# A change to a kernel

A Trainium2 kernel in raw Bass. Each change is traced through the code before it is run; then its result is given, and at the end why.

## The inputs

From the reference program:

~~~python
D_MODEL = 1024
BATCH = 1
SEQ = 1024
DEPTH = 1
GRID_W = 64
NORM_EPS = 1e-6
NEG_INF = -1e30
HY_D = D_MODEL // 4
HY_EMB = 33
HY_BANDS = (HY_EMB - 1) // 2
HY_FFN = 64
HY_MIN_DECAY = math.log(1e-2) / 1.5
HY_MAX_DECAY = math.log(1e-2) / 0.3
RW_N = 64
RW_D = D_MODEL // 2
RW_H = RW_D // RW_N
RW_W_LORA = 64
RW_A_LORA = 64
RW_G_LORA = 128
RW_GN_EPS = 64e-5
NA_HD = 64
NA_D = D_MODEL // 4
NA_H = NA_D // NA_HD
NA_KR = 8
NA_KC = 16
MIX_D = HY_D + RW_D + NA_D
IN_SIZES = (3 * HY_D, 3 * RW_D, RW_G_LORA, 2 * RW_W_LORA, 2 * RW_A_LORA, 3 * NA_D)
IN_D = sum(IN_SIZES)
MOE_GROUPS = 4
MOE_PER_GROUP = 8
MOE_EXPERTS = MOE_GROUPS * MOE_PER_GROUP
MOE_TOPK = 2
MOE_FF = 512
MOE_BLOCK = 256
kernel_name = 'hybrid_hyena_rwkv7_natten_hmoe_encoder'
~~~

The reference program's inputs, by name, type and shape:

~~~text
x: float32 [1, 1024, 1024]
norm1_g: float32 [1, 1024]
w_in: float32 [1, 1024, 3456]
hy_conv_w: float32 [1, 3, 768]
hy_conv_b: float32 [1, 768]
hy_w1: float32 [1, 33, 64]
hy_b1: float32 [1, 64]
hy_w2: float32 [1, 64, 64]
hy_b2: float32 [1, 64]
hy_w3: float32 [1, 64, 64]
hy_b3: float32 [1, 64]
hy_wout: float32 [1, 64, 512]
hy_freq: float32 [1, 64]
hy_skip: float32 [1, 256]
rw_mu: float32 [1, 3, 2, 512]
rw_w0: float32 [1, 2, 512]
rw_w2: float32 [1, 2, 64, 512]
rw_a0: float32 [1, 2, 512]
rw_a2: float32 [1, 2, 64, 512]
rw_kk: float32 [1, 512]
rw_ka: float32 [1, 512]
rw_rk: float32 [1, 8, 64]
rw_g2: float32 [1, 128, 512]
rw_ln_w: float32 [1, 512]
rw_ln_b: float32 [1, 512]
na_rpb: float32 [1, 4, 15, 31]
w_out: float32 [1, 1024, 1024]
norm2_g: float32 [1, 1024]
moe_wg: float32 [1, 1024, 4]
moe_bg: float32 [1, 4]
moe_we: float32 [1, 1024, 32]
moe_be: float32 [1, 32]
moe_w1: float32 [1, 32, 1024, 512]
moe_w3: float32 [1, 32, 1024, 512]
moe_w2: float32 [1, 32, 512, 1024]
norm_f_g: float32 [1024]
~~~

## The kernel

This version passes the check below. Parts that the changes do not touch are left out, as marked.

~~~python
import math
import numpy as np
import concourse.bass as bass
from concourse import mybir
from contextlib import ExitStack, contextmanager
class Memory:
    pass
F32 = mybir.dt.float32
F32R = mybir.dt.float32r
I32 = mybir.dt.int32
U32 = mybir.dt.uint32
ALU = mybir.AluOpType
# ... lines 13 to 15 left out
P = 128
D = 1024
L = 1024
KD = D // P
NT = L // P
HALF = 512
# ... lines 22 to 24 left out
T_HY, T_R, T_K, T_V = 0, 6, 10, 14
T_G, T_W, T_A, T_Q, T_NK, T_NV = 18, 19, 20, 21, 23, 25
# ... lines 27 to 31 left out
def bcast(ap, n, at=1):
    shape = list(ap.shape)
    shape.insert(at, n)
    return ap.unsqueeze(at).to_broadcast(shape)
def split_matmul(e, out, lhs, rhs, first, last):
    for n, (a, b) in enumerate(((0, 0), (0, 1), (1, 0))):
        m = e.matmul(out, lhs[a], rhs[b], start=first and n == 0, stop=last and n == 2)
# ... lines 39 to 42 left out
PAIRS = RW_D // P
CH = 64
# ... lines 45 to 51 stand in the diff
ORDER = [T_W, T_A, T_G]
for _p in range(PAIRS):
    ORDER += [T_R + _p, T_K + _p, T_V + _p]
ORDER += [T_HY + _c for _c in range(6)] + [T_NV, T_NV + 1, T_Q, T_Q + 1, T_NK, T_NK + 1]
LATE = 21
def front(nc, A, S, sem):
    ctx = ExitStack()
    with ctx:
        sb = lambda n, s, t=F32: ctx.enter_context(nc.sbuf_tensor(n, s, t))
        ps = lambda n, s: ctx.enter_context(nc.psum_tensor(n, s, F32))
        xt = [S.proj[:, t, :] for t in (T_R + 1, T_R + 2, T_K + 1, T_K + 2, T_V + 1, T_Q, T_Q + 1, T_NK)]
        junk, gb = S.proj[:, T_NK + 1, :], S.proj[:, T_NV, :]
# ... lines 64 to 68 left out
        bank = [ps(f"a_b{j}", [P, HALF]) for j in range(8)]
# ... lines 70 to 73 left out
        both = lambda i: max(full(i, 0), full(i, 1))
# ... lines 75 to 110 left out
        ep2, en2, ea2, a2 = ([halves[:, 2 * n + j, :] for j in range(2)] for n in range(4))
# ... lines 112 to 124 left out
        a_out, b_out, r_out, k_out = (sem(f"r_{n}_out") for n in ("a", "b", "r", "k"))
        v_out = [sem(f"r_v_out{j}") for j in range(2)]
        unit_done, rest_done = sem("r_unit"), sem("r_rest")
        span = lambda u: (u // 2, u % 2 * HF)
        pcol = lambda pair, c: par[:, pair, c:c + 1]
        with nc.Block() as block:
            @block.sync
            def _(e):
                e.dma_start(S.ident[:, :], A["ident"]).then_inc(g_in, 16)
                e.dma_start(gb, A["norm1_g"].to_broadcast([P, D])).then_inc(g_in, 16)
# ... lines 135 to 145 left out
                    e.dma_start(raw(i), A["w_in"][ORDER[i]]).then_inc(w_in[i % 4], 16)
                def store(u, d, slot, of, out):
# ... lines 148 to 153 stand in the diff
                        store(u, d, OP_V, vv[u % 2], v_out[u % 2])
                    if u % 2 == 1 and u + 1 < UNITS:
                        e.wait_ge(gate_full, u + 1)
                        e.dma_start(lw[:, :, :], A["rw_lora"][u // 2 + 1]).then_inc(lora, 16)
                def others(u):
# ... lines 159 to 161 left out
                    for d in range(2):
                        e.wait_ge(ra_done, 2 * u + d + 1)
                        if d == 0:
                            store(u, d, OP_A, ea2[d], a_out)
                        else:
                            p, at = span(u)
                            for c in range(2):
# ... lines 169 to 177 stand in the diff
                        load(t // 2 - 1)
                for to, of in ((pos, "hy_pos"), (w1, "hy_w1"), (w2, "hy_w2"), (w3, "hy_w3"), (fb, "hy_fb"), (wout, "hy_wout")):
                    e.dma_start(to, A[of]).then_inc(fil_in, 16)
# ... lines 181 to 188 left out
                for g in range(2 * CT):
                    if g % 2 == 0 and g // 2 + 3 < CT:
                        load(g // 2 + 3)
                    if g == G0 + 2:
                        e.wait_ge(combined, NT)
                        for n, of in enumerate((fsum, fdif)):
                            e.dma_start(S.filter[:, n, :, :], of).then_inc(f_stored, 16)
# ... lines 196 to 203 left out
                for n, of in enumerate((S.fsum, S.fdif)):
                    e.dma_start(of, S.filter[:, n, :, :]).then_inc(f_back, 16)
                e.wait_ge(f_back, 32)
                e.wait_ge(cu_in, 16)
                for out in v_out:
                    e.wait_ge(out, 16 * UNITS)
            @block.tensor
            def _(e):
# ... lines 212 to 253 left out
                def lora_in(u, s):
                    p, at = span(u)
# ... lines 256 to 265 left out
                def squares_and_gate(u):
                    p, at = span(u)
# ... lines 268 to 276 left out
                    e.matmul(gated[:, :], lw[:, 2, :], S.proj[:, T_G, at:at + HF], start=True, stop=True).then_inc(gate_full, 1)
# ... lines 278 to 288 left out
                def turn_signal(n):
                    c, h = n // 2, n % 2
                    if n == 0:
                        e.wait_ge(bon_free, UNITS)
                        e.wait_ge(gate_free, UNITS)
# ... lines 294 to 332 left out
            def _(e):
# ... lines 334 to 345 left out
                def high(i):
# ... lines 347 to 349 left out
                    e.activation(wh[i % 2][:, :, :], raw(i), ACT.Copy).then_inc(w_high, 1)
                def keep(i):
                    if i == LATE:
                        e.wait_ge(rest_done, UNITS)
                    if i == LATE + 1:
                        e.wait_ge(v_out[0], 16 * UNITS)
                        e.wait_ge(v_out[1], 16 * UNITS)
# ... lines 357 to 363 left out
                    else:
# ... lines 365 to 367 left out
                        e.activation(S.proj[:, t, 0:HALF], pp[i % 2][0][:, :], ACT.Copy).then_inc(kept_a, 1)
                def middle(u):
                    p, at = span(u)
# ... lines 371 to 377 left out
                    e.activation(rr, S.proj[:, T_R + p, at:at + HF], ACT.Identity, scale=pcol(p, C_MID)).then_inc(mid_r, 1)
                    if u >= 1:
                        e.wait_ge(kk_free, u)
                    e.activation(kk, S.proj[:, T_K + p, at:at + HF], ACT.Identity, scale=pcol(p, C_MID + 1)).then_inc(mid_k, 1)
# ... lines 382 to 384 left out
                    e.activation(vv[u % 2], S.proj[:, T_V + p, at:at + HF], ACT.Identity, scale=pcol(p, C_MID + 2)).then_inc(mid_v, 1)
                def sigmoids(u, s):
                    p, at = span(u)
# ... lines 388 to 394 stand in the diff
                    e.wait_ge(shifted, 3 * u + 2)
# ... lines 396 to 398 left out
                def key_scales(u):
                    p, at = span(u)
                    e.drain()
                    for d in range(2):
                        e.activation(kd2[d], a2[d], ACT.Identity, scale=pcol(p, C_KA), bias=pcol(p, C_KA1)).then_inc(kaff, 1)
# ... lines 404 to 411 stand in the diff
                    e.activation(en2[0], x2[0], ACT.Exp, scale=c)
# ... lines 413 to 415 left out
                    e.activation(en2[1], sg2[1], ACT.Exp, scale=c)
# ... lines 417 to 420 left out
                def gate_copy(u):
                    e.wait_ge(gate_full, u + 1)
                    e.drain()
                    e.activation(x2[1], gated[:, :], ACT.Copy).then_inc(gate_done, 1)
                def gate_out(u):
                    p, at = span(u)
                    if u + 1 < UNITS:
                        e.wait_ge(shifted, 3 * u + 4)
                    e.activation(S.proj[:, T_R + p, at:at + HF], gated[:, :], ACT.Copy, scale=pcol(p, C_LNW)).then_inc(gate_free, 1)
                def scaled_signal(n):
# ... lines 431 to 433 left out
                    if n in (2, 3):
# ... lines 435 to 441 stand in the diff
                    square_x(t)
# ... lines 443 to 501 left out
            def _(e):
# ... lines 503 to 522 left out
                def keep(i):
                    t = ORDER[i]
                    if i == LATE + 1:
                        e.wait_ge(v_out[0], 16 * UNITS)
                        e.wait_ge(v_out[1], 16 * UNITS)
# ... lines 528 to 548 left out
                def filter_taps(t):
# ... lines 550 to 553 left out
                    e.tensor_tensor(fl[b][:, :, :], pf[b][:, :].rearrange("p (d c) -> p d c", d=2),
                                    bcast(window[:, t, :], 2), ALU.mult).then_inc(windowed, 1)
# ... lines 556 to 576 left out
                def shifts(u):
                    p, at = span(u)
                    e.drain()
                    for o, t, c, ready in ((rr, T_R, MU_R, mid_r), (kk, T_K, MU_K, mid_k), (vv[u % 2], T_V, MU_V, mid_v)):
                        u_t = S.proj[:, t + p, :]
                        first, last = (1 if at == 0 else 0), (HF - 1 if at else HF)
# ... lines 583 to 588 left out
                        e.scalar_tensor_tensor(out=o[:, 0:last], in0=u_t[:, at + 1:at + 1 + last], scalar=pcol(p, c + 1),
                                               in1=o[:, 0:last], op0=ALU.mult, op1=ALU.add).then_inc(shifted, 1)
                def outputs(u):
                    p, at = span(u)
# ... lines 593 to 599 left out
                def decays(u):
                    p, at = span(u)
# ... lines 602 to 619 left out
                def keys(u):
                    p, at = span(u)
# ... lines 622 to 637 left out
                def products(u):
                    p, at = span(u)
# ... lines 640 to 643 left out
                    for d in range(2):
# ... lines 645 to 648 left out
                        e.tensor_tensor(a2[d], a2[d], en2[d], ALU.mult).then_inc(b_done, 1)
                        e.drain()
                        e.tensor_tensor(en2[d], en2[d], kd2[d], ALU.mult).then_inc(k_done, 1)
                    e.sem_inc(unit_done, 1)
                def convolution(n):
                    c, o = conv_of[n][0], conv_to(n)
                    u = S.proj[:, T_HY + c, :]
# ... lines 656 to 660 left out
                                           in1=o[:, 0:L - 1], op0=ALU.mult, op1=ALU.add).then_inc(convolved, 1)
# ... lines 662 to 668 stand in the diff
                def signal_rows(n):
                    c, h = n // 2, n % 2
# ... lines 671 to 715 left out
ROWS = L // HD
# ... lines 717 to 720 left out
def mixers(nc, A, S, sem):
    ctx = ExitStack()
    with ctx:
        sb = lambda n, s, t=F32: ctx.enter_context(nc.sbuf_tensor(n, s, t))
# ... lines 725 to 770 left out
        with nc.Block() as block:
            @block.sync
            def _(e):
# ... lines 774 to 790 left out
                e.dma_start(S.mask[:, :, :], A["rw_mask"]).then_inc(tables_in, 16)
                e.dma_start(S.level[:, :, :], A["rw_level"]).then_inc(tables_in, 16)
# ... lines 793 to 834 left out
            def _(e):
# ... lines 836 to 855 left out
                def back(n):
# ... lines 857 to 1016 left out
            def _(e):
                def odd_sums(done, before):
                    for i in range(FH):
                        if before < 8 * i + 4 <= done:
# ... lines 1021 to 1023 left out
                            e.activation(odd[:, 0, :, :], pk[1], ACT.Copy).then_inc(k_odd, 1)
                        if before < 8 * i + 8 <= done:
                            e.wait_ge(z_full, i + 1)
                            e.activation(odd[:, 1, :, :], pzf[1], ACT.Copy).then_inc(z_odd, 1)
# ... lines 1028 to 1032 left out
                for r in range(ROWS):
# ... lines 1034 to 1037 left out
                    for p in range(NPAIR):
                        e.wait_ge(p_turned[p], r + 1)
                        e.activation(pt[p][:, :, :], t_ps[p][:, :, :], ACT.Copy).then_inc(p_kept[p], 1)
                    odd_sums(done_by(r - 1), done_by(r - 2))
LEVELS = 6
BACK = ([(co, i) for co in range(2) for i in range(FH - 1)] + [(co, FH - 1) for co in range(2)]
        + [(co, i) for co in range(2, 2 * HY_C) for i in range(FH)])
TILES = PAIRS * NT
# ... lines 1046 to 1052 stand in the diff
def norm_unit(y, d, u):
    g, k = divmod(u, NT // 2)
# ... lines 1055 to 1098 left out
def load_operands(e, S, n, paced=False):
    p, i = n // NT * GP, n % NT
    for d in range(2):
        t = i if d == 0 else NT - 1 - i
        for g in range(GP):
            e.dma_start(operands(S, n % 2)[:, g, d, :, :], S.ops[p + g, d, t, :, :, :]).then_inc(S.op_in[n % 2], 16)
            if paced:
                e.wait_ge(S.op_in[n % 2], n // 2 * 64 + (2 * d + g + 1) * 16)
def rwkv_scan(nc, A, S, sem):
    ctx = ExitStack()
    with ctx:
        sb = lambda n, s, t=F32: ctx.enter_context(nc.sbuf_tensor(n, s, t))
# ... lines 1111 to 1114 left out
        rec = [room(T_G, 9)[:, j * n_rec:(j + 1) * n_rec].rearrange("p (g h d c) -> p g h d c", g=GP, h=2, d=2)
               for j in range(2)]
        y = room(T_K, 8).rearrange("p (d n c) -> p d n c", d=2, n=TILES)
        mask, level = S.mask, S.level
        eye, eyes = sb("s_eye", [P, CH]), sb("s_eyes", [P, HU, CH])
        carry = sb("s_carry", [P, PAIRS, 2, NCH])
        al = sb("s_al", [P, LEVELS - 1, 2 * HU, CH])
        h1, t1 = sb("s_h1", [P, 2 * HU, CH]), sb("s_t1", [P, 2 * HU, CH])
# ... lines 1123 to 1129 stand in the diff
        mid = sb("s_mid", [P, GP, 2, CH])
        stat = sb("s_stat", [P, 2, 2, 8])
# ... lines 1132 to 1134 left out
        bank = [t.rearrange("p (q c) -> p q c", q=4) for t in (*(lv[k][:, j, :] for k in range(GP) for j in range(2)), *w)]
        xs = [t[:, :, 0:2 * CH].rearrange("p b (q c) -> p b q c", q=2) for t in lv]
        ts = [t[:, :, 2 * CH:4 * CH].rearrange("p b (q c) -> p b q c", q=2) for t in lv]
# ... lines 1138 to 1144 stand in the diff
        nb = [t[:, GP * 2 * CH:HALF].rearrange("p (g d c) -> p g d c", g=GP, d=2) for t in w[2:4]]
        hs = [slice(0, CH), slice(CH, P)]
        slot = lambda j, g, h, d, s: rec[j][:, g, h, d, s * CH:(s + 1) * CH]
        units = [(h, d) for h in range(2) for d in range(2)]
        quarters = ((0, 0), (1, 1), (0, 1), (1, 0))
# ... lines 1150 to 1153 left out
        x_full, x_kept, th_full, th_kept = sem("s_x_full"), sem("s_x_kept"), sem("s_th_full"), sem("s_th_kept")
        hf_kept, akv_full, akv_kept = sem("s_hf_kept"), sem("s_akv_full"), sem("s_akv_kept")
# ... lines 1156 to 1161 stand in the diff
        unit_rows = lambda u: (4 + u if u < 4 else NT + u) + 1
        def steps(first, body, last):
# ... lines 1164 to 1166 left out
            last(STEPS - 1)
        with nc.Block() as block:
# ... lines 1169 to 1179 left out
            def _(e):
                mm = e.matmul
                def inverse_applied(m):
                    j = m % 2
                    e.wait_ge(hf_kept, m * 2 + 2)
                    e.wait_ge(akv_kept, m + 1)
                    for g in range(GP):
# ... lines 1187 to 1234 stand in the diff
                        e.wait_ge(summed_c, m + 1)
                    e.wait_ge(c_kept, m * 2 + (c + 1))
                    for g in range(GP):
                        for d in range(2):
                            k = c if d == 0 else 1 - c
                            for h in hs:
                                i = mm(nb[k][h, g, d, :], mq[h, k, 2 * g + d, 0:CH], (st[m % 2], mid)[c][h, g, d, :],
                                       start=False, stop=True, skip_group_check=True)
                    i.then_inc(c_full, 1)
                def outputs_by_state(m):
                    e.wait_ge(c_kept, m * 2 + 3)
                    for g in range(GP):
                        for d in range(2):
                            for h, c in quarters:
                                s0 = (st[m % 2], mid)[c if d == 0 else 1 - c]
                                i = mm(yb[h][hs[c], g, d, :], mq[hs[h], c, 2 * g + d, CH:2 * CH], s0[hs[h], g, d, :],
                                       start=False, stop=True, skip_group_check=True)
                    i.then_inc(y_full, 1)
                def products(f, g, back):
                    j = f % 2
                    if g == 0:
                        e.wait_ge(op_in[j], (f // 2 + 1) * 64)
                        if back is not None:
# ... lines 1258 to 1276 stand in the diff
                    if g == 1:
                        e.wait_ge(tm_kept, f * 4 + 2)
                    elif back is not None:
                        e.wait_ge(y_kept, back + 1)
                    for d in range(2):
                        for s in range(OP_A, N_OP):
                            i = e.transpose(trb[d][:, s - OP_A, :], op[j][:, g, d, s, :], S.ident[:, :])
                    i.then_inc(turned, 1)
                def a_k_v(f):
# ... lines 1286 to 1288 left out
                    for g in range(GP):
                        for h, d in units:
                            for c in range(2):
                                i = mm(akvb[hs[c ^ d], d, 2 * g + h, :], slot(j, g, h, d, S_KA)[hs[c], :],
                                       slot(j, g, h, d, S_V)[hs[c], :], start=True, stop=True)
                    i.then_inc(akv_full, 1)
                def step(n, back, front):
# ... lines 1296 to 1304 stand in the diff
                    if front is not None:
                        fill[4] = lambda: products(front, 0, back)
                        q6 = fill[6]
                        fill[6] = lambda: (products(front, 1, back), q6())
                        fill[7] = lambda: turn(front, 0, back)
                        fill[8] = lambda: turn(front, 1, back)
# ... lines 1311 to 1313 left out
                    for l in range(1, LEVELS):
                        first, last = l == 1, l == LEVELS - 1
                        e.wait_ge(al_ready, n * (LEVELS - 1) + l)
                        for g in range(GP):
# ... lines 1318 to 1321 left out
                            for q, p in pairs:
                                u = 2 * q + p
                                for c in range(2):
                                    to = xs[g][hs[c], p, q, :] if first else xs[g][hs[p], c, q, :]
# ... lines 1326 to 1348 left out
                        fill[2 * l - 1]()
                def first(f):
# ... lines 1351 to 1353 left out
                    turn(f, 1, None)
# ... lines 1355 to 1363 stand in the diff
                    outputs_by_state(m)
                steps(first, step, last)
            @block.vector
            def _(e):
                def maps(m):
                    e.wait_ge(mq_full, m + 1)
                    for c in range(2):
# ... lines 1371 to 1376 stand in the diff
                    for d in range(2):
                        k = c if d == 0 else 1 - c
                        s = e.tensor_tensor((mid, st[1 - m % 2])[c][:, :, d, :], nb[k][:, :, d, :],
                                            carry[:, p:p + GP, d, 2 * i + c].unsqueeze(2).to_broadcast([P, GP, CH]),
                                            ALU.mult)
                    s.then_inc(c_kept, 1)
# ... lines 1383 to 1394 stand in the diff
                    e.transpose(t1[:, :, :].rearrange("p u c -> p (u c)"), h1[:, :, :].rearrange("p u c -> p (u c)")
                                ).then_inc(t1_kept, 1)
                def step(n, back, front):
                    for l in range(1, LEVELS):
                        for g in range(GP):
                            e.wait_ge(x_full, n * 10 + (2 * (l - 1) + g + 1))
# ... lines 1401 to 1406 stand in the diff
                        if l == 2 and back is not None:
                            states(back, 0)
                        if l == 2 and unit_of(n) is not None:
                            unit_centre(e, y, stat, unit_of(n), u_centred)
                        if l == 3 and front is not None:
# ... lines 1412 to 1422 left out
                    for g in range(GP):
                        e.wait_ge(th_full, n * 10 + (8 + g + 1))
                        e.tensor_copy(hf[:, g, :, :].rearrange("p (q b) c -> p b q c", b=2), ts[g][:, :, :, :]).then_inc(hf_kept, 1)
                    if unit_of(n) is not None:
                        unit_scale(e, y, stat, unit_of(n), (u_root, unit_of(n) + 1), u_normed)
                def first(f):
                    products(f, 0)
                    products(f, 1)
                    turned_kept(f, 0)
# ... lines 1432 to 1437 stand in the diff
                    states(m, 0)
# ... lines 1439 to 1450 left out
                steps(first, step, last)
# ... lines 1452 to 1460 stand in the diff
                    yt = y.rearrange("p d (a i) c -> p a i d c", i=NT)
                    for h in range(2):
                        o = e.activation(yt[:, p * GP:(p + 1) * GP, TILE_ORDER.index(i), :, hs[h]], yb[h][:, :, :, :], ACT.Copy)
# ... lines 1464 to 1470 stand in the diff
                    e.activation(ir[j][:, :, :, 1, :].rearrange("p c e t -> p e c t"),
                                 op[j][:, :, :, OP_R, :].rearrange("p g d (c t) -> p (g d) c t", c=2), ACT.Copy
                                 ).then_inc(op_free, 1)
                def a_k_v(f):
                    e.wait_ge(akv_full, f + 1)
                    e.activation(rec[f % 2][:, :, :, :, 0:CH].rearrange("p g h d c -> p d (g h) c"), akvb, ACT.Copy
# ... lines 1477 to 1482 left out
                def step(n, back, front):
                    if back is not None:
                        inverse_applied(back)
                    for l in range(1, LEVELS):
                        if l > 1:
                            for g in range(GP):
                                e.wait_ge(x_kept, n * 10 + (2 * (l - 1) + g + 1))
                                e.activation(hu[:, g, :, :], hus[g], ACT.Copy).then_inc(hu_kept, 1)
# ... lines 1491 to 1507 left out
                def last(m):
# ... lines 1509 to 1516 left out
                for j in range(2):
                    for c in range(2):
                        e.activation(ir[j][:, c, :, 0, :], bcast(eye[:, :], GP * 2), ACT.Copy)
                e.activation(eyes[:, :, :], bcast(eye[:, :], HU), ACT.Copy).then_inc(eyes_ready, 1)
                steps(first, step, last)
            @block.gpsimd
            def _(e):
# ... lines 1524 to 1530 stand in the diff
                            e.wait_ge(th_full, before * 10 + 2)
# ... lines 1532 to 1538 stand in the diff
                        e.tensor_tensor(al[:, l - 1, :, :], ab, bcast(level[:, l, :], 2 * HU), ALU.mult).then_inc(al_ready, 1)
                def unit(u):
                    e.wait_ge(y_kept, unit_rows(u))
                    sum_directions(e, y, u, u_summed)
                def step(n, back, front):
                    if unit_of(n) is not None:
# ... lines 1545 to 1548 left out
def clear_beyond(e, S, zero, done):
    e.dma_start(S.ys[EXPERTS:BLOCKS, :, :].rearrange("b p d -> p b d"), bcast(zero, OVER)).then_inc(done, 16)
# ... lines 1551 to 1554 left out
FF = 512
# ... lines 1556 to 1559 left out
def output_and_router(nc, A, S, sem, w_in):
    ctx = ExitStack()
    with ctx:
        sb = lambda n, s, t=F32: ctx.enter_context(nc.sbuf_tensor(n, s, t))
# ... lines 1564 to 1567 left out
        gb = sb("o_g", [P, D])
# ... lines 1569 to 1574 left out
        at = lambda n, s, t: nc.alloc_sbuf_tensor_at(n, s, F32R, offset=S.proj_at + t * L * 4)
# ... lines 1576 to 1606 left out
        with nc.Block() as block:
            @block.sync
            def _(e):
                e.dma_start(wr[:, :, :], A["w_router"]).then_inc(par_in, 16)
                e.dma_start(br[:, :], A["b_router"].to_broadcast([P, NL])).then_inc(par_in, 16)
                e.dma_start(gb[:, :], A["norm2_g"].to_broadcast([P, D])).then_inc(par_in, 16)
# ... lines 1613 to 1644 left out
            def _(e):
# ... lines 1646 to 1710 left out
                e.matmul(ptot, tri[:, 1, :], sofar[:, NT, :], start=False, stop=True, skip_group_check=True).then_inc(ids_full, 1)
            @block.vector
            def _(e):
# ... lines 1714 to 1809 left out
                for t in range(NT):
                    last = t == NT - 1
# ... lines 1812 to 1836 left out
            def _(e):
                def high(t):
                    e.wait_ge(gated, t + 1)
                    e.activation(mh[t % 2], token_tile(t), ACT.Copy).then_inc(m_high, 1)
                high(0)
                for k in range(KD):
                    e.wait_ge(S.wo_in[k // 2], 32)
                    e.activation(wh[:, k, :], wo[:, k, :], ACT.Copy).then_inc(w_high, 1)
# ... lines 1845 to 1847 left out
                for t in range(NT):
# ... lines 1849 to 1860 left out
                    e.activation(h2t[:, 4:8, :], tp[1][:, :, :], ACT.Copy).then_inc(kept, 1)
# ... lines 1862 to 1872 left out
def load_matrix(e, A, room, n, j, which, done):
    of = A[("moe_w1", "moe_w3", "moe_w2")[n]]
    e.dma_start(room[n][j], of[ds(which, 1), :, :, :].rearrange("o p k c -> (o p) k c")).then_inc(done, 16)
def experts(nc, A, S, sem, w_in):
    ctx = ExitStack()
    with ctx:
        sb = lambda n, s, t=F32: ctx.enter_context(nc.sbuf_tensor(n, s, t))
# ... lines 1880 to 1882 left out
        act, at = S.proj[:, 26, 0:FF], S.proj[:, 26, FF:2 * FF].rearrange("p (k c) -> p k c", c=P)
# ... lines 1884 to 1891 left out
        py = [ps(f"e_py{j}", [P, HALF]) for j in range(2)]
# ... lines 1893 to 1899 left out
        Q, ROWS = EXPERTS, 2 * NT
# ... lines 1901 to 1904 left out
        base, slot, beyond_at, is_over = (sb(f"q_{n}", [P, ROWS]) for n in ("base", "slot", "beyond", "is_over"))
# ... lines 1906 to 1924 left out
        with nc.Block() as block:
# ... lines 1926 to 2004 left out
            def _(e):
                def split(j, s):
                    e.activation(rh[s % RING][:, :], piece(j, s), ACT.Copy).then_inc(high, 1)
# ... lines 2008 to 2013 left out
                def expert(j, n, half_n, next_half):
# ... lines 2015 to 2036 left out
                    e.activation(at, pa[:, :, :], ACT.Copy).then_inc(a_kept, 1)
# ... lines 2038 to 2042 left out
                    e.activation(yo[j][:, 0:HALF], py[0][:, :], ACT.Copy).then_inc(y_kept, 1)
# ... lines 2044 to 2198 left out
        with nc.Block() as block:
# ... lines 2200 to 2243 left out
            def _(e):
                def body(b):
# ... lines 2246 to 2251 left out
                    e.tensor_copy(at, pa[:, :, :]).then_inc(f_ak, 1)
# ... lines 2253 to 2266 left out
def combine(nc, A, S, sem, out):
    ctx = ExitStack()
    with ctx:
        sb = lambda n, s, t=F32: ctx.enter_context(nc.sbuf_tensor(n, s, t))
        ps = lambda n, s: ctx.enter_context(nc.psum_tensor(n, s, F32))
        gb = S.proj[:, 8, :]
# ... lines 2273 to 2283 left out
        with nc.Block() as block:
            @block.sync
            def _(e):
                e.dma_start(gb, A["norm_f_g"].to_broadcast([P, D])).then_inc(par_in, 16)
# ... lines 2288 to 2350 left out
    def sem(name, kept=False):
        s = (whole if kept else ctx).enter_context(nc.semaphore(name))
        if not kept:
            used.append(s)
        return s
    yield sem
    S.cleared.close()
    S.cleared, S.past = ctx, used
# ... lines 2359 to 2361 left out
def program(nc, A, out):
    ctx = ExitStack()
    with ctx:
        sb = lambda n, s, t=F32: ctx.enter_context(nc.sbuf_tensor(n, s, t))
        S = Memory()
        S.cleared, S.past = ExitStack(), []
        S.proj = sb("proj", [P, CT, L])
        S.proj_at = nc.sbuf_base - CT * L * 4
        S.ident, S.ones = sb("ident", [P, P]), sb("ones", [P, 1])
        S.rpar = sb("rpar", [P, PAIRS, N_PAR])
        S.carry = sb("carry", [P, PAIRS, 2, NCH])
        S.norm = sb("hy_norm", [P, HY_C])
        S.x2 = S.proj[:, 0:NT, :]
        dram = lambda n, s, t=F32: nc.dram_tensor(n, s, t, kind="Internal").ap()
        S.ops = dram("scan_operands", (PAIRS, 2, NT, P, N_OP, P))
        S.filter = dram("hyena_filter", (P, 2, NT, HY_D))
        S.h2d = dram("h2_rows", (L, D))
        S.ys = dram("expert_rows", (BLOCKS, BLK, D))
        views = lambda t: S.proj[:, t:t + 2, :].rearrange("p t (n c) -> p (t n) c", c=HY_D)
        S.ztok, S.fsum, S.fdif = (views(T_HY + 2 * j) for j in range(3))
        S.cu0 = S.proj[:, T_V + 2:T_V + 4, :].rearrange("p t c -> p (t c)").rearrange(
            "p (o s n f) -> p o s n f", o=2, s=2, n=HT)
        held = ExitStack()
        S.late = held.enter_context(nc.sbuf_tensor("late", [P, 4, L], F32, side="right"))
# ... lines 2386 to 2393 stand in the diff
        held.close()
        S.logits, S.gate = sb("logits", [P, NT, NL]), sb("gate", [P, NT, 2])
        S.place = sb("place", [P, NT, 2], U32)
        S.ids = sb("ids", [P, BLOCKS + 1], U32)
        S.picked = sb("picked", [P, NT, 2, EXPERTS])
        S.rank = sb("rank", [P, NT, 2])
        S.total = sb("total", [P, EXPERTS])
        S.gmax, S.top = sb("gmax", [P, NT]), sb("top", [P, 2, NT])
        S.token, S.iota = sb("token", [P, NT]), sb("iota", [P, P])
        S.idx = [sb(f"idx{j}", [P, 1], U32) for j in range(2)]
        S.over = sb("over", [P, OVER + 1], I32)
# ... lines 2405 to 2415 left out
def hyena_consts(I):
    L=1024; D=256
# ... lines 2418 to 2455 left out
def rw_consts(I):
    o={}
    L=1024
    mu=I['rw_mu'][0]
    rows=[mu[0,0],mu[0,1],mu[1,0],mu[1,1],mu[2,0],mu[2,1],I['rw_w0'][0,0],I['rw_w0'][0,1],I['rw_a0'][0,0],I['rw_a0'][0,1],
          I['rw_kk'][0],I['rw_ka'][0],I['rw_rk'][0].reshape(-1),I['rw_ln_w'][0],I['rw_ln_b'][0]]
    o['rw_par']=np.ascontiguousarray(np.stack(rows).reshape(15,4,128).transpose(2,1,0))
    lo=np.stack([I['rw_w2'][0].reshape(128,4,128),I['rw_a2'][0].reshape(128,4,128),I['rw_g2'][0].reshape(128,4,128)])
    o['rw_lora']=np.ascontiguousarray(lo.transpose(2,1,0,3))
    r=np.ones((128,L),np.float32); r[:,::64]=0
# ... lines 2466 to 2473 stand in the diff
def moe_consts(I):
    o={}
    o['w_out']=np.ascontiguousarray(I['w_out'][0].reshape(8,128,1024).transpose(1,0,2))
    wr=np.concatenate([I['moe_wg'][0],I['moe_we'][0]],1)
    o['w_router']=np.ascontiguousarray(wr.reshape(8,128,36).transpose(1,0,2))
# ... lines 2479 to 2491 left out
    I = {name: np.asarray(a) for name, a in inputs.items()}
# ... lines 2493 to 2504 left out
~~~

## The check

Each version is built for the chip and then run in the instruction-level simulator with its race detector on. The run must end, and the outputs must be finite and agree with the reference within bounds. A version can fail by a data race, a semaphore race, a deadlock, NaN or inf, wrong values, a read of memory that it has not written, or a refusal by the build. The simulator fills memory that was never written with NaN and refuses most reads of bytes that still belong to an earlier tile.

## Change 1, to the kernel above

~~~diff
--- before.py
+++ after.py
@@ -45,7 +45,8 @@
 NCH = L // CH
 DECAY_C = float(np.exp(-0.5))
 MU_R, MU_K, MU_V, W0, A0, C_KK, C_KA, C_RK, C_LNW, C_LNB, C_MID, C_KA1, N_PAR = 0, 2, 4, 6, 8, 10, 11, 12, 13, 14, 15, 18, 19
-OP_R, OP_A, OP_K, OP_V, OP_B, N_OP = 0, 1, 2, 3, 4, 5
+OP_R, OP_A, OP_KB0, OP_V, OP_KB1, N_OP = 0, 1, 2, 3, 4, 5
+OP_KB = (OP_KB0, OP_KB1)
 HF = HALF
 UNITS = 2 * PAIRS
 G0 = 13
@@ -148,6 +149,12 @@
                     p, at = span(u)
                     e.dma_start(S.ops[p, d, at // P:at // P + 4, :, slot, :].rearrange("t p c -> p t c"),
                                 of.rearrange("p (t c) -> p t c", c=P)).then_inc(out, 16)
+                def store_exchanged(u, d, other, of, out):
+                    p, at = span(u)
+                    for c in range(2):
+                        to = 1 - c if other else c
+                        e.dma_start(S.ops[p, d, at // P:at // P + 4, :, OP_KB[c], to * CH:(to + 1) * CH].rearrange("t p c -> p t c"),
+                                    of.rearrange("p (t k c) -> p t k c", k=2, c=CH)[:, :, c, :]).then_inc(out, 16)
                 def values(u):
                     e.wait_ge(shifted, 3 * u + 3)
                     for d in range(2):
@@ -169,9 +176,9 @@
                                 e.dma_start(S.ops[p, d, at // P:at // P + 4, :, OP_A, (1 - c) * CH:(2 - c) * CH].rearrange("t p c -> p t c"),
                                             ea2[d].rearrange("p (t k c) -> p t k c", k=2, c=CH)[:, :, c, :]).then_inc(a_out, 16)
                         e.wait_ge(b_done, 2 * u + d + 1)
-                        store(u, d, OP_B, a2[d], b_out)
+                        store_exchanged(u, d, True, a2[d], b_out)
                         e.wait_ge(k_done, 2 * u + d + 1)
-                        store(u, d, OP_K, en2[d], k_out)
+                        store_exchanged(u, d, False, en2[d], k_out)
                 for t in range(NT):
                     e.dma_start(xt[t], A["x"][t * P:(t + 1) * P, :]).then_inc(x_in[t], 16)
                     if t in (2, 4):
@@ -388,7 +395,7 @@
                     for d in range(2):
                         e.wait_ge(z_full, 4 * u + 2 * s + d + 1)
                         if s == 1 and u >= 1:
-                            e.wait_ge(b_out, 32 * u)
+                            e.wait_ge(b_out, 64 * u)
                         e.activation((sg2, a2)[s][d], zw[d][:, :], ACT.Sigmoid, bias=pcol(p, (W0, A0)[s] + d)).then_inc(sig, 1)
                 def key_squares(u):
                     p, at = span(u)
@@ -404,8 +411,8 @@
                 def exponentials(u):
                     c = DECAY_C
                     if u >= 1:
-                        for out in (r_out, k_out):
-                            e.wait_ge(out, 32 * u)
+                        e.wait_ge(r_out, 32 * u)
+                        e.wait_ge(k_out, 64 * u)
                         e.wait_ge(a_out, 48 * u)
                     e.wait_ge(x_done, 2 * u + 1)
                     e.activation(ep2[0], x2[0], ACT.Exp, scale=-c)
@@ -435,7 +442,7 @@
                         e.wait_ge(z_ready, 1)
                     if n == 4:
                         e.wait_ge(r_out, 32 * UNITS)
-                        e.wait_ge(k_out, 32 * UNITS)
+                        e.wait_ge(k_out, 64 * UNITS)
                     e.activation(conv_to(n), S.proj[:, T_HY + c, :], ACT.Identity, bias=vec[:, c, 3:4],
                                  scale=vec[:, c, 1:2]).then_inc(scaled, 1)
                 for t in range(NT):
@@ -662,7 +669,7 @@
                     if n in (1, 3):
                         if n == 1:
                             e.wait_ge(a_out, 48 * UNITS)
-                            e.wait_ge(b_out, 32 * UNITS)
+                            e.wait_ge(b_out, 64 * UNITS)
                         e.drain()
                         e.tensor_tensor(zc[:, n // 2, :], conv_to(n - 1), conv_to(n), ALU.mult).then_inc(z_ready, 1)
                         e.drain()
@@ -1046,7 +1053,7 @@
 GP = 2
 STEPS = TILES // GP
 SLOTS = 9
-S_AKV, S_A, S_K, S_V, S_B, S_BR, S_BA, S_KR, S_KA = range(SLOTS)
+S_AKV, S_A, S_KB0, S_V, S_KB1, S_RR0, S_RR1, S_KA, S_BA = range(SLOTS)
 HU = 4
 TILE_ORDER = [3, 4, 2, 5, 1, 6, 0, 7]
 NORM_UNITS = 8
@@ -1123,7 +1130,8 @@
         tt, xx = sb("s_tt", [P, GP, HU, CH]), sb("s_xx", [P, GP, 2, 2, CH])
         hu = sb("s_hu", [P, GP, 2, 2 * CH])
         hf = sb("s_hf", [P, GP, HU, CH])
-        pu = sb("s_pu", [P, 2, HU, 2 * CH])
+        pu = sb("s_pu", [P, 2, HU, CH])
+        vu = [sb(f"s_vu{j}", [P, 2, HU, 2, CH]) for j in range(2)]
         ir = [sb(f"s_ir{j}", [P, 2, GP * 2, 2, CH]) for j in range(2)]
         mq = sb("s_mq", [P, 2, GP * 2, 2 * CH])
         st = [sb(f"s_st{j}", [P, GP, 2, CH]) for j in range(2)]
@@ -1138,7 +1146,7 @@
         hus = [t[:, 0, 4 * CH:8 * CH].rearrange("p (q c) -> p q c", q=2) for t in lv]
         pub = [t.rearrange("p (u c) -> p u c", u=HU) for t in w[0:2]]
         mqb = [t.rearrange("p (e c) -> p e c", e=GP * 2) for t in w[0:2]]
-        gb = [t.rearrange("p (d k c) -> p d k c", d=2, k=2) for t in w[0:2]]
+        gb = [t.rearrange("p (d s c) -> p d s c", d=2, s=4) for t in w[0:2]]
         trb = [t.rearrange("p (s c) -> p s c", s=4) for t in w[2:4]]
         akvb = wb[1][:, :, 0:HU * CH].rearrange("p d (u c) -> p d u c", u=HU)
         yb = [t[:, 0:GP * 2 * CH].rearrange("p (g d c) -> p g d c", g=GP, d=2) for t in w[2:4]]
@@ -1156,6 +1164,7 @@
         pu_full, pu_kept, mq_full, mq_kept = sem("s_pu_full"), sem("s_pu_kept"), sem("s_mq_full"), sem("s_mq_kept")
         c_full, c_kept, y_full, y_kept = sem("s_c_full"), sem("s_c_kept"), sem("s_y_full"), sem("s_y_kept")
         by_u, summed_c, hu_kept = sem("s_by_u"), sem("s_summed_c"), sem("s_hu_kept")
+        u_kept = [sem(f"s_u_kept{d}") for d in range(2)]
         u_summed, u_centred, u_squared, u_eps, u_root, u_normed = (
             sem(f"s_u_{n}") for n in ("summed", "centred", "squared", "eps", "root", "normed"))
         unit_of = lambda n: n - 6 if 6 <= n < 10 else n - 10 if 14 <= n < STEPS else None
@@ -1187,48 +1196,41 @@
                         for u, (h, d) in enumerate(units):
                             for c in range(2):
                                 r = hs[c ^ d]
-                                i = mm(pub[d][hs[c], 2 * g + h, :], hf[r, g, u, :], rec[j][r, g, h, d, 0:2 * CH], start=True, stop=True)
+                                i = mm(pub[d][hs[1 - c], 2 * g + h, :], hf[r, g, u, :], rec[j][r, g, h, d, 0:2 * CH], start=True, stop=True)
                             if g == GP - 1 and h == 1:
                                 i.then_inc(pu_full, 1)
-                def outputs_by_v(m):
+                def outputs_by_vu(m):
                     j = m % 2
                     e.wait_ge(akv_kept, min(m + 2, STEPS))
+                    for d in range(2):
+                        e.wait_ge(u_kept[d], m + 1)
                     for g in range(GP):
-                        for h, d in units:
-                            for c in hs:
-                                mm(yb[h][c, g, d, :], slot(j, g, h, d, S_KR)[c, :], slot(j, g, h, d, S_V)[c, :],
-                                   start=(g == 0 and d == 0), stop=False, skip_group_check=True)
+                        for d in range(2):
+                            for h in range(2):
+                                for c in range(2):
+                                    i = mm(yb[h][hs[c], g, d, :], slot(j, g, h, d, (S_RR0, S_RR1)[c]), vu[j][:, d, 2 * g + h, c, :],
+                                           start=(g == 0 and d == 0), stop=False, skip_group_check=True)
+                    i.then_inc(by_u, 1)
                 def chunk_maps(m):
                     j = m % 2
                     e.wait_ge(pu_kept, m * 2 + 2)
                     for g in range(GP):
                         for d in range(2):
                             for c, h in quarters:
-                                i = mm(mqb[c][hs[h], 2 * g + d, :], pu[hs[c], d, 2 * g + h, CH:2 * CH],
-                                       rec[j][hs[c], g, h, d, S_B * CH:(S_BR + 1) * CH], start=True, stop=True)
+                                at = rec[j][hs[1 - c], g, h, d, :].rearrange("p (s c) -> p s c", c=CH)
+                                i = mm(mqb[c][hs[h], 2 * g + d, :], pu[hs[1 - c], d, 2 * g + h, :],
+                                       at[:, S_KB0:S_RR0 + 1:3, :] if c == 0 else at[:, S_KB1:S_RR1 + 1:2, :], start=True, stop=True)
                     i.then_inc(mq_full, 1)
                 def chunk_sums(m):
                     j = m % 2
                     e.wait_ge(by_u, m + 1)
                     for g in range(GP):
                         for d in range(2):
-                            for c, h in quarters:
-                                r = hs[c]
-                                mm(nb[c][hs[h], g, d, :], slot(j, g, h, d, S_B)[r, :], pu[r, d, 2 * g + h, 0:CH],
-                                   start=False, stop=False, skip_group_check=True)
-                            for c, h in quarters:
-                                r = hs[c]
-                                i = mm(nb[c][hs[h], g, d, :], slot(j, g, h, d, S_K)[r, :], slot(j, g, h, d, S_V)[r, :],
-                                       start=False, stop=False, skip_group_check=True)
+                            for c in range(2):
+                                for h in range(2):
+                                    i = mm(nb[c][hs[h], g, d, :], slot(j, g, h, d, (S_KB0, S_KB1)[c]), vu[j][:, d, 2 * g + h, c, :],
+                                           start=False, stop=False, skip_group_check=True)
                     i.then_inc(summed_c, 1)
-                def outputs_by_u(m):
-                    j = m % 2
-                    for g in range(GP):
-                        for h, d in units:
-                            for c in hs:
-                                i = mm(yb[h][c, g, d, :], slot(j, g, h, d, S_BR)[c, :], pu[c, d, 2 * g + h, 0:CH],
-                                       start=False, stop=False, skip_group_check=True)
-                    i.then_inc(by_u, 1)
                 def states(m, c):
                     if c == 0:
                         e.wait_ge(mq_kept, m + 1)
@@ -1258,19 +1260,20 @@
                             e.wait_ge(mq_kept, back + 1)
                     else:
                         e.wait_ge(g_kept, f * 2 + 1)
-                    for k, s in ((0, OP_B), (1, OP_K)):
-                        for h, c in quarters:
-                            mm(gb[h][hs[c], 0, k, :], op[j][hs[h], g, 0, s, hs[c]],
-                               op[j][hs[h], g, 0, OP_R:OP_A + 1, hs[c]], start=True, stop=True)
+                    two = lambda at, c, last: at[:, c:last + 1:last - c, :]
                     ra = op[j][:, g, 1, OP_R:OP_A + 1, :].rearrange("p s (c t) -> p (s c) t", c=2)
+                    k_of = lambda h, c, d: op[j][hs[h], g, d, OP_KB[c], hs[c]]
+                    b_of = lambda h, c, d: op[j][hs[h], g, d, OP_KB[c], hs[1 - c]]
                     for h, c in quarters:
-                        mm(gb[h][hs[c], 1, 1, :], op[j][hs[h], g, 1, OP_K, hs[c]],
-                           ra[hs[h], 0:4:3, :] if c == 0 else ra[hs[h], 1:3, :], start=True, stop=True)
+                        mm(two(gb[h][hs[c], 0, :, :], c, 2), k_of(h, c, 0), op[j][hs[h], g, 0, OP_R:OP_A + 1, hs[c]], start=True, stop=True)
                     for h, c in quarters:
-                        mm(gb[h][hs[c], 1, 0, 0:CH], op[j][hs[h], g, 1, OP_B, hs[c]], ra[hs[h], c, :], start=True, stop=True)
+                        mm(gb[h][hs[1 - c], 0, c, :], b_of(h, c, 0), op[j][hs[h], g, 0, OP_R, hs[c]], start=True, stop=True)
                     for h, c in quarters:
-                        i = mm(gb[h][hs[1 - c], 1, 0, CH:2 * CH], op[j][hs[h], g, 1, OP_B, hs[c]], ra[hs[h], 3 - c, :],
-                               start=True, stop=True)
+                        mm(gb[h][hs[c], 0, 3, :], b_of(h, c, 0), op[j][hs[h], g, 0, OP_A, hs[c]], start=True, stop=True)
+                    for h, c in quarters:
+                        mm(two(gb[h][hs[c], 1, :, :], c, 2), k_of(h, c, 1), two(ra[hs[h], :, :], c, 3 - c), start=True, stop=True)
+                    for h, c in quarters:
+                        i = mm(two(gb[h][hs[1 - c], 1, :, :], c, 3), b_of(h, c, 1), two(ra[hs[h], :, :], c, 3 - c), start=True, stop=True)
                     i.then_inc(g_full, 1)
                 def turn(f, g, back):
                     j = f % 2
@@ -1296,9 +1299,9 @@
                     nothing = lambda: None
                     fill = [nothing] * 10
                     if back is not None:
-                        fill[0] = lambda: (inverse_applied(back), outputs_by_v(back))
-                        fill[1] = lambda: (chunk_maps(back), outputs_by_u(back))
-                        fill[2] = lambda: chunk_sums(back)
+                        fill[0] = lambda: inverse_applied(back)
+                        fill[1] = lambda: outputs_by_vu(back)
+                        fill[2] = lambda: (chunk_maps(back), chunk_sums(back))
                         fill[3] = lambda: states(back, 0)
                         fill[5] = lambda: states(back, 1)
                         fill[6] = lambda: outputs_by_state(back)
@@ -1355,9 +1358,8 @@
                     a_k_v(f)
                 def last(m):
                     inverse_applied(m)
-                    outputs_by_v(m)
+                    outputs_by_vu(m)
                     chunk_maps(m)
-                    outputs_by_u(m)
                     chunk_sums(m)
                     states(m, 0)
                     states(m, 1)
@@ -1371,6 +1373,12 @@
                         i = e.tensor_tensor(mq[:, c, :, :], mqb[c][:, :, :],
                                             ir[m % 2][:, c, :, :, :].rearrange("p e q c -> p e (q c)"), ALU.add)
                     i.then_inc(mq_kept, 1)
+                def corrected(m):
+                    e.wait_ge(pu_full, m * 2 + 2)
+                    for c in range(2):
+                        r = hs[1 - c]
+                        i = e.tensor_copy(vu[m % 2][r, 1, :, c, :], pub[1][r, :, 0:CH])
+                    i.then_inc(u_kept[1], 1)
                 def states(m, c):
                     e.wait_ge(c_full, m * 2 + (c + 1))
                     p, i = m // NT * GP, m % NT
@@ -1383,12 +1391,14 @@
                 def products(f, g):
                     e.wait_ge(g_full, f * 2 + (g + 1))
                     for h in range(2):
-                        i = e.tensor_tensor(rec[f % 2][:, g, h, :, S_BR * CH:SLOTS * CH].rearrange("p d (k c) -> p d k c", k=2),
-                                            gb[h][:, :, :, :], bcast(mask[:, :, :], 2, 2), ALU.mult)
+                        i = e.tensor_tensor(rec[f % 2][:, g, h, :, S_RR0 * CH:SLOTS * CH],
+                                            gb[h].rearrange("p d s c -> p d (s c)"), mask[:, :, :], ALU.mult)
                     i.then_inc(g_kept, 1)
                 def turned_kept(f, g):
                     e.wait_ge(turned, f * 2 + (g + 1))
-                    e.tensor_copy(rec[f % 2][:, g, :, 1, S_A * CH:S_BR * CH].rearrange("p h (s c) -> p h s c", c=CH),
+                    e.tensor_copy(vu[f % 2][:, 1, 2 * g:2 * g + 2, :, :],
+                                  bcast(trb[1][:, OP_V - OP_A, :].rearrange("p (h t) -> p h t", h=2), 2, 2))
+                    e.tensor_copy(rec[f % 2][:, g, :, 1, S_A * CH:S_RR0 * CH].rearrange("p h (s c) -> p h s c", c=CH),
                                   trb[1].rearrange("p s (h c) -> p h s c", h=2)).then_inc(tm_kept, 1)
                 def blocks(f):
                     e.wait_ge(h1_ready, f * 2 + 2)
@@ -1401,6 +1411,8 @@
                             e.tensor_tensor(xx[:, g, :, :, :].rearrange("p b q c -> p b (q c)"), lv[g][:, :, 0:2 * CH],
                                             eyes[:, :, :].rearrange("p (b q) c -> p b (q c)", b=2), ALU.add).then_inc(x_kept, 1)
                         if l == 1 and back is not None:
+                            corrected(back)
+                        if l == 2 and back is not None:
                             maps(back)
                         if l == 1 and unit_of(n) is not None:
                             unit_mean(e, y, stat, unit_of(n), (u_summed, unit_of(n) + 1))
@@ -1432,6 +1444,7 @@
                     turned_kept(f, 1)
                     blocks(f)
                 def last(m):
+                    corrected(m)
                     unit_mean(e, y, stat, NORM_UNITS - 2, (u_summed, NORM_UNITS - 1))
                     unit_centre(e, y, stat, NORM_UNITS - 2, u_centred)
                     maps(m)
@@ -1452,9 +1465,15 @@
             @block.scalar
             def _(e):
                 def inverse_applied(m):
+                    e.wait_ge(pu_full, m * 2 + 1)
+                    for c in range(2):
+                        r = hs[1 - c]
+                        i = e.activation(vu[m % 2][r, 0, :, c, :], pub[0][r, :, 0:CH], ACT.Copy)
+                    i.then_inc(u_kept[0], 1)
                     for d in range(2):
-                        e.wait_ge(pu_full, m * 2 + (d + 1))
-                        e.activation(pu[:, d, :, :], pub[d][:, :, :], ACT.Copy).then_inc(pu_kept, 1)
+                        if d == 1:
+                            e.wait_ge(u_kept[1], m + 1)
+                        e.activation(pu[:, d, :, :], pub[d][:, :, CH:2 * CH], ACT.Copy).then_inc(pu_kept, 1)
                 def outputs(m):
                     p, i = m // NT, m % NT
                     e.wait_ge(y_full, m + 1)
@@ -1464,7 +1483,9 @@
                     o.then_inc(y_kept, 1)
                 def turned_kept(f, g):
                     e.wait_ge(turned, f * 2 + (g + 1))
-                    e.activation(rec[f % 2][:, g, :, 0, S_A * CH:S_BR * CH].rearrange("p h (s c) -> p h s c", c=CH),
+                    e.activation(vu[f % 2][:, 0, 2 * g:2 * g + 2, :, :],
+                                 bcast(trb[0][:, OP_V - OP_A, :].rearrange("p (h t) -> p h t", h=2), 2, 2), ACT.Copy)
+                    e.activation(rec[f % 2][:, g, :, 0, S_A * CH:S_RR0 * CH].rearrange("p h (s c) -> p h s c", c=CH),
                                  trb[0].rearrange("p s (h c) -> p h s c", h=2), ACT.Copy).then_inc(tm_kept, 1)
                 def receptances(f):
                     j = f % 2
@@ -1524,7 +1545,7 @@
                 e.wait_ge(eye_ready, 1)
                 def levels(f, before):
                     for g in range(GP):
-                        ab = rec[f % 2][:, g, :, :, S_BA * CH:S_KR * CH].rearrange("p h d c -> p (h d) c")
+                        ab = rec[f % 2][:, g, :, :, S_BA * CH:SLOTS * CH].rearrange("p h d c -> p (h d) c")
                         hh = h1[:, g * HU:(g + 1) * HU, :]
                         e.wait_ge(g_kept, f * 2 + (g + 1))
                         if before is not None and g == 0:
@@ -1532,7 +1553,7 @@
                         e.tensor_tensor(hh, ab, bcast(level[:, 0, :], HU), ALU.mult)
                         e.drain()
                         e.tensor_tensor(hh, hh, bcast(eye[:, :], HU), ALU.add).then_inc(h1_ready, 1)
-                    ab = rec[f % 2][:, :, :, :, S_BA * CH:S_KR * CH].rearrange("p g h d c -> p (g h d) c")
+                    ab = rec[f % 2][:, :, :, :, S_BA * CH:SLOTS * CH].rearrange("p g h d c -> p (g h d) c")
                     for l in range(1, LEVELS):
                         if before is not None:
                             e.wait_ge(x_full, before * 10 + 2 * l)
@@ -2386,8 +2407,8 @@
         with semaphores(nc, ctx, S) as sem:
             front(nc, A, S, sem)
         S.mix = sb("mix", [P, KD, L])
-        S.mask = S.proj[:, T_HY, 0:2 * P].rearrange("p (k c) -> p k c", k=2)
-        S.level = S.proj[:, T_HY, 2 * P:2 * P + LEVELS * CH].rearrange("p (l c) -> p l c", l=LEVELS)
+        S.mask = S.proj[:, T_HY, 0:4 * P].rearrange("p (d c) -> p d c", d=2)
+        S.level = S.proj[:, T_HY, 4 * P:4 * P + LEVELS * CH].rearrange("p (l c) -> p l c", l=LEVELS)
         with semaphores(nc, ctx, S) as sem:
             S.op_in = [sem(f"s_op_in{j}", True) for j in range(2)]
             mixers(nc, A, S, sem)
@@ -2466,8 +2487,8 @@
     o['rw_reset']=r
     o['rw_heads']=np.kron(np.eye(2),np.ones((64,64))).astype(np.float32)
     s=np.arange(128)[:,None]%64; t=np.arange(64)[None]
-    m=np.stack([np.stack([s<=t,s<t]),np.stack([s>=t,s>t])])
-    o['rw_mask']=np.ascontiguousarray(m.transpose(2,0,1,3).reshape(128,2,128)).astype(np.float32)
+    m=np.stack([np.stack([s<=t,s<=t,s<t,s<t]),np.stack([s>=t,s>=t,s>t,s>t])])
+    o['rw_mask']=np.ascontiguousarray(m.transpose(2,0,1,3).reshape(128,2,256)).astype(np.float32)
     lv=np.stack([(s//(2*b)==t//(2*b))&(s//b!=t//b) for b in (1,2,4,8,16,32)])
     o['rw_level']=np.ascontiguousarray(lv.transpose(1,0,2)).astype(np.float32)
     return o
~~~

### Trace

1. Inventory, in diff order.
- Constants: OP_K/OP_B become OP_KB0=2, OP_KB1=4, with OP_V=3 and N_OP=5 kept.
- front: `store_exchanged` makes two DMAs per call. The `b_out`/`k_out` thresholds go from 32 to 64 per unit.
- Scan slots are renamed: RR0=5, RR1=6, KA=7, BA=8. `pu` is halved, `vu[2]` and `u_kept[2]` are new, and `gb` is viewed with s=4.
- TensorE: U goes to rows hs[1-c]. outputs_by_v/u merge into `outputs_by_vu`. chunk_maps, chunk_sums, products and the fill order change.
- VectorE: `corrected` is new, maps moves to l==2, and products/turned_kept change.
- ScalarE: inverse_applied and turned_kept change. GpSimd: the BA slice changes.
- Mask/level views and the `rw_mask` data change.

2. Are the DMA counts closed? One unit gives 2 directions x 2 chunks x 16 = 64 on `b_out` and likewise on `k_out`. Unit 1 waits for 64, unit 7 for 448, the finish for 64*8=512. `r_out` stays at 32 and `a_out` at 48 per unit. Every printed wait agrees.

3. Is every byte of the two slots stored? K chunk c goes to KB[c] columns c; B chunk c goes to KB[c] columns 1-c. So KB0=[K0|B0] and KB1=[B1|K1]: four half slots, all written. Each source view is [128,4,64] and matches its destination. The final waits on both sums stand in ScalarE at n==4 and VectorE at n==1.

4. Products, d=0. `two(...,c,2)` gives slots 0:3:2 = {0,2} for c=0 and 1:3:1 = {1,2} for c=1, on rows hs[c]: K against R and A. B against R goes to slot c on rows hs[1-c]; B against A goes to slot 3 on rows hs[c]. Thus RR0=[K0R0;B0R0] and RR1=[B1R1;K1R1], with KA and BA full.
For d=1, `ra` holds R0,R1,A1,A0 because A is stored exchanged. `two(ra,c,3-c)` picks {0,3} or {1,2}, the right A chunk. The B output goes to {0,3} or {1,3} on rows hs[1-c], so BA stays on its former exchanged rows. All 4x128 rows are filled in both directions.

5. Do row tiles collide there? Row tile h always writes bank gb[h]; the halves c are column tiles. Every matmul starts afresh and none accumulates, so cleared bits lose nothing. The Trainium skill's PSUM page warns only of different row tiles in one bank x quadrant, which does not occur.

6. Mask: m has shape (2,4,128,64), transposed and reshaped to (128,2,256), in order RR0, RR1, KA, BA: inclusive twice, strict twice. The vector operands are [128,2,256] each. In `S.proj[:,T_HY]` the mask takes columns 0 to 511 and level takes 512 to 895, inside the 1024 row and not overlapping. Both loads use these views. The waits guarding the enlarged T_HY range are left out.

7. U placement. inverse_applied for d=0 reads rows hs[c] and writes hs[1-c]. For d=1 it reads hs[1-c], where A chunk c and AKV chunk c sit, and writes hs[1-c]. B chunk c is on rows hs[1-c] of KBc and RRc, so they match. In each pub bank a row tile meets one column half only.

8. Who writes `vu` before its first read? turned_kept copies trb index OP_V-OP_A=2, seen as [128,2,64] and broadcast to [128,2,2,64], into both c copies. Copy c then has V chunk c on rows hs[c]. `corrected` and ScalarE overwrite rows hs[1-c] with U: vu[r,d,:,c,:] is [64,4,64] from pub[r,:,0:64]. The contraction over 128 rows is K_c V_c + B_c U_c.
TensorE waits for `u_kept[d] >= m+1` for both d. Each signal is on the last copy of the same strict-FIFO engine. U overwrites V on the same engine, separated by a TensorE round trip: pu_full follows akv_kept, which follows the turning.

9. Reuse of `vu`. In step n, back=n-1 and front=n+1 share parity. Is V(front) written while back is still read? TensorE reads it in fill[1] and fill[2]; transposes into trb come in fill[7] and fill[8]. The copy waits for `turned`, and the PSUM page's matmul order makes that later than the reads. The same order protects rec, whose new products start at fill[4].

10. PSUM reuse. pub[0]: ScalarE alone reads it after pu_full 2m+1. pub[1]: VectorE reads after 2m+2, then ScalarE waits for `u_kept[1]`, so the two readers never meet. chunk_maps overwrites these banks only after pu_kept 2m+2, which covers all four reads. outputs_by_vu keeps the akv_kept wait guarding w[2:4].

11. Accumulation bits. At g=0,d=0 the start flag fires once per h and c, clearing both quadrant pairs of w[2] and w[3]. Later products are in other columns and overwrite. chunk_sums follows with cleared nb columns, states adds to them, and outputs_by_state adds to yb. No start falls between.

12. chunk_maps. c=0 picks slots 2:6:3={2,5} on rows hs[1], B0 and B0R0; c=1 picks 4:7:2={4,6} on rows hs[0], B1 and B1R1. The moving size is 2x64=128, matching mqb's 128 columns. `pu` with CH columns supplies the A part on the same rows. Row tile 1-c writes bank c only.

13. Deadlock? For back=0, n=1: fill[0] yields pu_full 2. VectorE reaches `corrected` after the l=1 x_full values and has already signalled x_kept; ScalarE waits for u_kept[1]=1, then signals pu_kept. fill[1] waits for u_kept, fill[2] for pu_kept. At l=2 VectorE gives x_kept, then maps waits for mq_full from fill[2], then states waits for fill[3], which needs mq_kept. That order is acyclic, on the structure printed. In `last`, `corrected` precedes maps and TensorE keeps the same sequence.

14. Does later maps race with receptances(front) writing ir of the same parity? products(front,0) waits for mq_kept back+1 before any g_full or turned of front. The placement of receptances is left out, but it needs front's operands and has no wait of its own, so it rests on one of those signals.

15. Space: vu adds 8192 bytes, pu returns 2048, net 6144. The printed tensors come to roughly 150,000 outside and 44,000 inside the scan, leaving well over 5 KiB of about 212,992. The rec size is unchanged: 2x4608 floats fill nine rows exactly.

16. Weighing: no fault followed from the printed lines. The riskiest new access is U over broadcast V in `vu`, read across 128 rows; `e.wait_ge(u_kept[d], m + 1)` closes it. Residual doubt lies in unseen T_HY guards. The forecast is a pass.

Verdict before the run: it passes the check (chance of passing: 82 in 100).

### Result

The version passed the check.

## Why change 1 passed

A near version failed with a data race:

~~~text
PsumBankConflict: PSUM bank conflict (core 0): Activation READ(s_w0) and the earlier DVE READ(s_w0) both use PSUM bank 5, partitions 0-31, and nothing orders them: the earlier instruction is DVE instruction #789 and engine Activation is only synchronized with DVE instructions through #785.
Prior Instruction I-11910 : DVE TensorCopy out=[dt.float32@proj_set+6720:[[27648, 64], [128, 4], [1, 64]]] in=[dt.float32@s_w0_set+512:[[1024, 64], [128, 4], [1, 64]]]  update:S[s_u_kept1]++1
[cut]
~~~

From that version to this one:

~~~diff
--- before.py
+++ after.py
@@ -1132,5 +1132,5 @@
         hf = sb("s_hf", [P, GP, HU, CH])
         pu = sb("s_pu", [P, 2, HU, CH])
-        vu = [S.proj[:, 6 + j, :].rearrange("p (d u c t) -> p d u c t", d=2, u=HU, c=2) for j in range(2)]
+        vu = [sb(f"s_vu{j}", [P, 2, HU, 2, CH]) for j in range(2)]
         ir = [sb(f"s_ir{j}", [P, 2, GP * 2, 2, CH]) for j in range(2)]
         mq = sb("s_mq", [P, 2, GP * 2, 2 * CH])
@@ -1472,5 +1472,6 @@
                     i.then_inc(u_kept[0], 1)
                     for d in range(2):
-                        e.wait_ge(pu_full, m * 2 + (d + 1))
+                        if d == 1:
+                            e.wait_ge(u_kept[1], m + 1)
                         e.activation(pu[:, d, :, :], pub[d][:, :, CH:2 * CH], ACT.Copy).then_inc(pu_kept, 1)
                 def outputs(m):
~~~

The fragile place is `pub[1]`, now read by two engines. VectorE's `corrected` copies U from `pub[1][r, :, 0:CH]`. ScalarE's `inverse_applied` then copies `pub[1][:, :, CH:2 * CH]` into `pu`. The columns are disjoint, but both lie in one bank and share partitions. The message treats an unordered read against a read there as a conflict, and the PSUM page says the same of the chip: any two engines on one bank and quadrant collide, reads included.

The near version made ScalarE wait only on `e.wait_ge(pu_full, m * 2 + (d + 1))`. At d=1 that is 2m+2, the very value `corrected` waits for, so TensorE released both readers at once. The message names the DVE TensorCopy reading `s_w0_set+512` with update `s_u_kept1`, that is, the last copy of `corrected`. The Activation side is printed only as a READ of s_w0 in bank 5; it is likely the d=1 `pu` copy.

This version puts `e.wait_ge(u_kept[1], m + 1)` before that copy. The increment sits on the second and last VectorE copy, and `corrected` has itself waited for 2m+2, so the data is also ready. `pub[0]` has one reading engine, ScalarE. `chunk_maps` rewrites both banks only after `pu_kept` reaches 2m+2.

The trace in hindsight. The forecast was right. Step 10 decided it: ScalarE waits for `u_kept[1]`, "so the two readers never meet". Step 16 named another access, U over V in `vu`, as the riskiest, although the near failure lies in the bank of step 10.

Step 10, "all four reads": counted by instruction there are six, three per pub bank. The wait covers all six.

Step 15, "44,000 inside the scan": the printed scan tensors add up to 50,048 bytes with `vu` at 8192 and `pu` at 2048; 43,904 is the sum before the net growth of 6144. Room remains either way.

Step 6 left the T_HY guards open and step 14 the placement of `receptances`. Both rested on left-out lines, and the pass settles them for the simulator only.

To carry over. When a change gives a PSUM bank and quadrant a second reading engine, check that one reader is ordered after the other's completion, by its own wait or through another engine, not merely after the same producer count, even where both only read and their columns are disjoint.
